# A change to a kernel

A Trainium2 kernel in Tile. Each change is traced through the code before it is run; then its result is given, and at the end why.

## The inputs

From the reference program:

~~~python
D_MODEL = 1024
BATCH = 1
SEQ = 256
DEPTH = 2
HEAD_DIM = 64
A_HEADS = 8
IDX_HEADS = 4
IDX_DIM = 64
TOPK_MAX = 256
B_HEADS = 4
B_VDIM = 2 * HEAD_DIM
D_A = A_HEADS * HEAD_DIM
D_B = B_HEADS * B_VDIM
FFN_HIDDEN = -(-8 * D_MODEL // (3 * 256)) * 256
ROPE_THETA = 10000.0
EPS = 1e-6
DENSE_Q_BLOCK = 128
SPARSE_Q_BLOCK = 32
POS_OFFSET_MAX = 4096
IN_WIDTHS = (D_A, D_A, D_A,
             IDX_HEADS * IDX_DIM, IDX_DIM, IDX_HEADS,
             B_HEADS * 2 * HEAD_DIM, B_HEADS * 2 * HEAD_DIM, D_B,
             2 * D_MODEL)
D_IN = sum(IN_WIDTHS)
kernel_name = "hybrid_dsa_diffattn_gated_swiglu"
_drawn_inputs = setup_inputs
def setup_inputs(seed: int = 0) -> dict:
    key = jax.random.key(seed)
    ks = jax.random.split(key, 20)
    f32 = jnp.float32
    def dense(k, shape, fan_in):
        return jax.random.normal(k, shape, f32) * (fan_in ** -0.5)
    def gain(k, shape):
        return 1.0 + 0.02 * jax.random.normal(k, shape, f32)
    x = jax.random.normal(ks[0], (BATCH, SEQ, D_MODEL), f32)
    offset = jax.random.randint(ks[1], (BATCH, 1), 0, POS_OFFSET_MAX, dtype=jnp.int32)
    positions = (offset + jnp.arange(SEQ, dtype=jnp.int32)[None, :]).astype(jnp.int32)
    return {
        "x": x,
        "positions": positions,
        "attn_norm": gain(ks[2], (DEPTH, D_MODEL)),
        "w_in": dense(ks[3], (DEPTH, D_MODEL, D_IN), D_MODEL),
        "gate_bias": 0.1 * jax.random.normal(ks[4], (DEPTH, 2 * D_MODEL), f32),
        "a_q_norm": gain(ks[5], (DEPTH, HEAD_DIM)),
        "a_k_norm": gain(ks[6], (DEPTH, HEAD_DIM)),
        "idx_k_norm": gain(ks[7], (DEPTH, IDX_DIM)),
        "b_q_norm": gain(ks[8], (DEPTH, HEAD_DIM)),
        "b_k_norm": gain(ks[9], (DEPTH, HEAD_DIM)),
        "diff_lambda": 0.1 * jax.random.normal(ks[10], (DEPTH, 4, HEAD_DIM), f32),
        "b_subln": gain(ks[11], (DEPTH, B_VDIM)),
        "w_up_a": dense(ks[12], (DEPTH, D_A, D_MODEL), D_A),
        "w_up_b": dense(ks[13], (DEPTH, D_B, D_MODEL), D_B),
        "w_out": dense(ks[14], (DEPTH, D_MODEL, D_MODEL), D_MODEL),
        "ffn_norm": gain(ks[15], (DEPTH, D_MODEL)),
        "w_ffn_in": dense(ks[16], (DEPTH, D_MODEL, 2 * FFN_HIDDEN), D_MODEL),
        "w_ffn_out": dense(ks[17], (DEPTH, FFN_HIDDEN, D_MODEL), FFN_HIDDEN),
    }
def setup_inputs(seed=0):
    import zlib
    import numpy as np
    out = dict(_drawn_inputs(seed))
    spreads = {}
    factors = {'a_q_norm': 8.0,
     'a_k_norm': 8.0,
     'idx_k_norm': 3.534,
     'b_q_norm': 3.821,
     'b_k_norm': 3.76,
     'b_subln': 3.839}
    for name, (base, spread) in spreads.items():
        noise = np.random.default_rng([zlib.crc32(name.encode()), seed]).standard_normal(out[name].shape)
        drawn = base * np.exp(spread * noise) if base else spread * noise
        out[name] = __import__('jax').numpy.asarray(drawn.astype(out[name].dtype))
    for name, factor in factors.items():
        out[name] = (out[name] * factor).astype(out[name].dtype)
    return out
~~~

## The kernel

This version passes the check below. Parts that the changes do not touch are left out, as marked.

~~~python
import math
from contextlib import ExitStack
import numpy as np
import concourse.bass as bass
import concourse.tile as tile
from concourse import mybir
from concourse._compat import with_exitstack
F32 = mybir.dt.float32
F32R = mybir.dt.float32r
I32 = mybir.dt.int32
AF = mybir.ActivationFunctionType
ALU = mybir.AluOpType
AX = mybir.AxisListType
PSUM = bass.MemoryType.PSUM
P = 128
S = 256
D = 1024
DEPTH = 2
NT = S // P
FF = 2816
NFI = FF // P
NFO = NFI // 2
EARLY = 3
TAIL = 3
EPS = 1e-6
TOPK = S // 4
NEG = -1.0e30
MARK = -3.0e38
CUT = -1.0e37
A_Q, A_K, A_V = 0, 512, 1024
IDX = 1536
IDXW = 256 + 64 + 4
B_Q, B_K, B_V = IDX + IDXW, IDX + IDXW + 512, IDX + IDXW + 1024
GATE = IDX + IDXW + 1536
LAM_INIT = [0.8 - 0.6 * math.exp(-0.3 * l) for l in range(DEPTH)]
KIND = {"aq": 0, "ak": 1, "ik": 2, "bq": 3, "bk": 4}
DIST = 0
RING = 5
RAWS = 5
PARTS = 1
T2K = 17
BEHIND = -150
STEPS = (2, 3, 4, 6, 7, 8)
A_AT, B_AT = (1, 6), (1, 3)
QK_T, IX_T, SC_AT = 4, 4, 1
WARM = 4
MM = 3
def unit_order():
    o = [("ix", 0), ("ix", 1)]
    def blk(n):
        o.extend([(n, 0), (n, 1)])
    blk("ak")
    o.append(("gA", 0))
    blk("aq"), blk("av")
    o.append(("gA", 1))
    blk("bk")
    o.append(("gA", 2))
    blk("bq"), blk("bv")
    o.append(("gA", 3))
    blk("uA")
    o.extend([("gB", i) for i in range(4)])
    blk("uB")
    o.extend([("wo", i) for i in range(4)])
    for i in range(NFI):
        o.append(("fi", i))
        if i % 2 and 0 <= (i - 3) // 2 < NFO - TAIL:
            o.append(("fo", (i - 3) // 2))
    o.extend([("fo", i) for i in range(NFO - TAIL, NFO)])
    return o
ORDER = unit_order()
PACKED = [u for u in ORDER if u[0] != "ix"]
@with_exitstack
def tile_trunk(ctx, tc, x, positions, wpk, widx, gnorm, gcol, gqk, dlam, subln, const, invf, out):
    nc = tc.nc
    cp = ctx.enter_context(tc.tile_pool(name="cp", bufs=1))
    wp = ctx.enter_context(tc.tile_pool(name="wp", bufs=1))
    pp = ctx.enter_context(tc.tile_pool(name="pp", bufs=1))
    tp = ctx.enter_context(tc.tile_pool(name="tp", bufs=2))
    sp = ctx.enter_context(tc.tile_pool(name="sp", bufs=6))
    ps = ctx.enter_context(tc.tile_pool(name="ps", bufs=4, space=PSUM))
    def small(w, name, tag=None, bufs=6):
        return sp.tile([P, w], F32, name=name, tag=tag or f"s{w}", bufs=bufs)
    def t2k(shape, name, dt=F32):
        return tp.tile(shape, dt, name=name, tag="t2k", bufs=T2K)
    def b8(shape, name, dt=F32):
        return pp.tile(shape, dt, name=name, tag="b8", bufs=5)
    def bank(name):
        return ps.tile([P, 512], F32, name=name, tag="ps", bufs=8)
# ... lines 89 to 99 left out
    def split_half(prio=0):
        i, j = divmod(split[0], 2)
        split[0] += 1
        src, w = seq[i]
        c = slice(j * (w // 2), (j + 1) * (w // 2))
        with tc.high_priority(offset=prio):
            if j == 0:
                ready.append([wp.tile([P, 2048], F32R, name=f"w{h}{i}", tag="w" + h, bufs=RING) for h in "hl"])
            hi, lo = ready[i]
            raw = wp.tile([P, 1024], F32, name=f"raw{i}{j}", tag="raw", bufs=RAWS)[:, :w // 2]
# ... lines 110 to 116 left out
    def ensure(k):
        while split[0] < 2 * min(k + 1, len(seq)):
            split_half(BEHIND)
    def unit(l, name, i, kc, w):
        u = uidx[(l, name, i)]
        ensure(u + DIST)
        return [a[:, :kc * w].rearrange("p (a b) -> p a b", a=kc) for a in ready[u]]
    clock = {"q": 0, "n": 0}
    pend = []
    def later(d, fn):
        clock["n"] += 1
        pend.append((clock["q"] + d, clock["n"], fn))
    def tick():
        clock["q"] += 1
        while True:
            due = sorted([p for p in pend if p[0] <= clock["q"]], key=lambda p: p[:2])
            if not due:
                return
            pend.remove(due[0])
            due[0][2]()
    def thread(steps, start):
        for i, s in steps:
            later(start + i, s)
    def drain():
        while pend:
            tick()
    def mm3(acc, stat, mov, first, last):
        (sh, sl), (mh, ml) = stat, mov
        nc.tensor.matmul(acc, lhsT=sh, rhs=mh, start=first, stop=False)
        nc.tensor.matmul(acc, lhsT=sh, rhs=ml, start=False, stop=False)
        nc.tensor.matmul(acc, lhsT=sl, rhs=mh, start=False, stop=last)
    def tok(xT, kc, t):
        return [a[:, kc, t * P:(t + 1) * P] for a in xT]
    def transposes(b, src, chunks):
        for j, c in enumerate(chunks):
            nc.tensor.transpose(b[:, j * P:(j + 1) * P], src[:, c * P:(c + 1) * P], ident)
    xs = [cp.tile([P, D], F32, name=f"x{t}") for t in range(NT)]
    for c in range(2):
        nc.sync.dma_start(xs[0][:, 512 * c:512 * c + 512], x[0, :P, 512 * c:512 * c + 512])
    cst = cp.tile([P, 3 * P], F32, name="cst")
    ident, cb = cst[:, :P], cst[:, P:3 * P]
    mhalf = cp.tile([P, 8], F32, name="mhalf")
    nc.gpsimd.memset(mhalf, -0.5)
    def gain_row(row, name):
        g = [t2k([P, 512], f"{name}{c}") for c in range(2)]
        for c in range(2):
            nc.sync.dma_start(g[c], gnorm[row:row + 1, 512 * c:512 * c + 512].to_broadcast([P, 512]))
        return g
    junk = cp.tile([P, 512], F32, name="junk")
    def rsqrt(dst, src, n):
        w = dst.shape[-1]
        nc.gpsimd.tensor_scalar(dst, src, 1.0 / n, EPS, ALU.mult, ALU.add)
        nc.gpsimd.tensor_tensor(dst, dst, mhalf[:, :w], ALU.pow)
    def hilo(dh, dl_, src):
        nc.scalar.activation(dh, src, AF.Copy)
        nc.vector.tensor_tensor(dl_, src, dh.bitcast(F32), ALU.subtract)
    def heads(v, n):
        return v.rearrange("p (h d) -> p h d", h=n)
    def halves(v):
        return v.rearrange("p h (two d) -> p h two d", two=2)
    def new_norm(name, g):
        return {"h": {}, "g": g, "name": name, "ss": {},
                "T": (b8([P, 8, S], name + "Th", F32R), b8([P, 8, S], name + "Tl", F32R))}
    def norm_half(N, t, c):
        if t not in N["ss"]:
            N["ss"][t] = small(2, f"{N['name']}ss{t}")
        cs = slice(512 * c, 512 * c + 512)
        nc.scalar.activation(junk, xs[t][:, cs], AF.Square, accum_out=N["ss"][t][:, c:c + 1])
    def norm_sum(N, t):
        N["r", t] = r = small(1, f"{N['name']}r{t}")
        ss = N["ss"][t]
        nc.gpsimd.tensor_tensor(r, ss[:, 0:1], ss[:, 1:2], ALU.add)
        rsqrt(r, r, D)
    def norm_scale(N, t):
        r = N["r", t]
        for c in range(2):
            cs = slice(512 * c, 512 * c + 512)
            N["h"][t, c] = t2k([P, 512], f"{N['name']}h{t}{c}")
            nc.vector.scalar_tensor_tensor(N["h"][t, c], xs[t][:, cs], r, N["g"][c], ALU.mult, ALU.mult)
    def norm_T(N, t):
        for g in range(2):
            b = bank(f"{N['name']}T{t}{g}")
            transposes(b, N["h"][t, g], range(4))
            hilo(*[a[:, 4 * g:4 * g + 4, t * P:(t + 1) * P] for a in N["T"]], heads(b, 4))
    gbc = cp.tile([P, DEPTH, 16], F32, name="gbc")
    def consts_in(l):
        gq = t2k([P, 512], f"gq{l}")[:, :320].rearrange("p (a b) -> p a b", a=5)
        nc.sync.dma_start(gq, gqk[l:l + 1, :].to_broadcast([P, 320]).rearrange("p (a b) -> p a b", a=5))
        sb = cp.tile([P, 1], F32, name=f"sb{l}")
        nc.sync.dma_start(sb, subln[l:l + 1, :].rearrange("o p -> p o"))
        dl = t2k([P, 512], f"dl{l}")
        nc.sync.dma_start(dl[:, :256], dlam[l:l + 1, :].to_broadcast([P, 256]))
        if l == 0:
            nc.sync.dma_start(gbc, gcol)
        return gq, dl, sb
    with tc.manual_schedule(engines={mybir.EngineType.DVE, mybir.EngineType.Activation}):
        idle = t2k([P, 512], "idle")
        nc.vector.memset(idle, 0.0)
        warm = bank("warm")
        for _ in range(WARM):
            nc.tensor.matmul(warm, lhsT=idle[:, :P], rhs=idle, start=True, stop=True)
        posi = cp.tile([P, NT], I32, name="posi")
        nc.scalar.dma_start(posi, positions.rearrange("o (t p) -> p (o t)", p=P))
        ivf = cp.tile([P, 32], F32, name="ivf")
# ... lines 221 to 223 left out
        NA = new_norm("a0", gain_row(0, "ga0"))
# ... lines 225 to 230 left out
        MAGIC = 12582912.0
        posf = cp.tile([P, NT], F32, name="posf")
# ... lines 233 to 239 left out
        av = ang.rearrange("p (t two d) -> p two t d", t=NT, two=2)
# ... lines 241 to 250 left out
        pl = cp.tile([P, NT, 2, 64], F32, name="plain")
# ... lines 252 to 268 left out
    def layer_consts(l, gq, dl, sb):
        nc.gpsimd.tensor_scalar(sb, sb, 1.0 - LAM_INIT[l], None, ALU.mult)
        tabs = []
        for t in range(NT):
            cg = pp.tile([P, 5, 64], F32, name=f"cg{l}{t}", tag=f"cg{t}")
            sg = pp.tile([P, 5, 64], F32, name=f"sg{l}{t}", tag=f"sg{t}")
            nc.gpsimd.tensor_tensor(cg, gq, plain[t][:, 0:1, :].to_broadcast([P, 5, 64]), ALU.mult)
            gv = gq.rearrange("p a (two d) -> p a two d", two=2)
            for half in range(2):
                nc.gpsimd.tensor_tensor(
                    sg[:, :, 32 * half:32 * half + 32], gv[:, :, 1 - half, :],
                    plain[t][:, 1:2, 32 * half:32 * half + 32].to_broadcast([P, 5, 32]), ALU.mult)
            tabs.append((cg, sg))
        dv = dl[:, :256].rearrange("p (a two d) -> p a two d", a=2, two=2)
        pr = heads(dl[:, 256:384], 2)
        nc.vector.tensor_tensor(pr, dv[:, :, 0, :], dv[:, :, 1, :], ALU.mult)
        e2 = cp.tile([P, 2], F32, name=f"e2{l}")
        nc.vector.tensor_reduce(e2, pr, AX.X, ALU.add)
        nlam = cp.tile([P, 1], F32, name=f"nlam{l}")
        def lam():
            tc.keep_in_program_order(nc.scalar.activation(e2, e2, AF.Exp))
            nc.vector.tensor_tensor(nlam, e2[:, 1:2], e2[:, 0:1], ALU.subtract)
            nc.vector.tensor_scalar(nlam, nlam, -LAM_INIT[l], None, ALU.add)
        return tabs, sb, nlam, lam
    lays = [layer_consts(0, *C0), None]
    def rope(dst, src, cg, sg, n, name):
        b = t2k([P, 512], name + "b")[:, :n * 64]
        nc.vector.tensor_tensor(dst, src, cg[:, None, :].to_broadcast([P, n, 64]), ALU.mult)
        nc.vector.tensor_tensor(halves(heads(b, n)), halves(src)[:, :, ::-1, :],
                                halves(sg[:, None, :].to_broadcast([P, n, 64])), ALU.mult)
        nc.vector.tensor_tensor(dst, dst, heads(b, n), ALU.add)
    def qk_finish(acc, l, t, kind, dst, rq=None):
        name = f"{kind}{l}{t}"
        cg, sg = lays[l][0][t]
        i = KIND[kind]
        r = small(8, name + "r") if rq is None else rq
        for h in range(8):
            nc.scalar.activation(junk[:, 64 * h:64 * h + 64], acc[:, 64 * h:64 * h + 64], AF.Square,
                                 accum_out=r[:, h:h + 1])
        rsqrt(r, r, 64)
        if rq is None:
            src = t2k([P, 512], name + "xn")
            nc.vector.tensor_tensor(heads(src, 8), heads(acc, 8), r[:, :, None].to_broadcast([P, 8, 64]), ALU.mult)
        else:
            src = acc
            nc.vector.tensor_scalar(r, r, 0.125, None, ALU.mult)
        q = t2k([P, 512], name + "q")
        rope(heads(q, 8), heads(src, 8), cg[:, i, :], sg[:, i, :], 8, name)
        def fin():
            b = bank(name + "T")
            transposes(b, q, range(4))
            nc.scalar.activation(dst(), heads(b, 4), AF.Copy)
        later(QK_T, fin)
    def idx_finish(acc, l, t, I):
        name = f"ix{l}{t}"
        cg, sg = lays[l][0][t]
        iw = I["iw"][t]
        nc.vector.tensor_scalar(iw, acc[:, 320:324], 0.5, None, ALU.mult)
        r = small(1, name + "r")
        nc.scalar.activation(junk[:, :64], acc[:, 256:320], AF.Square, accum_out=r)
        rsqrt(r, r, 64)
        q = t2k([P, 512], name + "q")
        rope(heads(q[:, :256], 4), heads(acc[:, :256], 4), plain[t][:, 0, :], plain[t][:, 1, :], 4, name)
        kn = q[:, 384:448]
        nc.vector.tensor_scalar(kn, acc[:, 256:320], r, None, ALU.mult)
        rope(heads(q[:, 256:320], 1), heads(kn, 1), cg[:, 2, :], sg[:, 2, :], 1, name + "k")
        nc.vector.tensor_copy(q[:, 320:384], q[:, 256:320])
        def fin():
            b = bank(name + "T")
            transposes(b, q, range(3))
            nc.scalar.activation(I["iqT"][t], heads(b[:, :256], 2), AF.Copy)
            nc.scalar.activation(I["ikT"][:, t * P:(t + 1) * P], b[:, 256:384], AF.Copy)
            later(SC_AT, lambda: indexer(l, t, I))
        later(IX_T, fin)
    def indexer(l, t, I):
        K = (t + 1) * P
        o = S - K
        name = f"sc{l}{t}"
        iqT, ikT, iw, nb = I["iqT"][t], I["ikT"], I["iw"][t], I["nb"][t]
# ... lines 348 to 369 left out
    def qk(st, name, qT, kT, c, K):
        st["d"] = [bank(f"{name}l{j}") for j in range(2)]
        for i in range(2):
            for j in range(2):
                nc.tensor.matmul(st["d"][j][:, i * S:i * S + K], lhsT=qT[64 * j:64 * j + 64, c + i, :],
                                 rhs=kT[64 * j:64 * j + 64, c + i, :K], start=True, stop=True)
    def exps(st, name, c, K, bias, s, rq):
        i = c % 2
        m = t2k([P, 512], name + "m")
# ... lines 379 to 384 left out
        for j in range(2):
            nc.scalar.activation(m[:, j * S:j * S + K], m[:, j * S:j * S + K], AF.Exp, bias=mx[:, j:j + 1],
                                 scale=r[:, j:j + 1], accum_out=s[:, j:j + 1])
        return m
    def pair_steps(st, first, exp_fn, T_fn, pv_fn, fin):
        return [
            (0, lambda: (first(), st["qk"](0), exp_fn(0), exp_fn(1))),
            (STEPS[0], lambda: T_fn(0)),
            (STEPS[1], lambda: (T_fn(1), pv_fn(0))),
            (STEPS[2], lambda: (st["qk"](2), exp_fn(2), exp_fn(3), pv_fn(1))),
            (STEPS[3], lambda: T_fn(2)),
            (STEPS[4], lambda: (T_fn(3), pv_fn(2))),
            (STEPS[5], lambda: (pv_fn(3), fin())),
        ]
    def attn_a(l, t, q, kT, v, nb, yT, rq):
        K = (t + 1) * P
        n = t + 1
        st = {"e": {}, "eT": {}}
        def first():
            st["pv"] = bank(f"Apv{l}{t}")
            st["s"] = small(8, f"As{l}{t}", "As", 2)
        st["qk"] = lambda c: qk(st, f"A{l}{t}{c}", q[t], kT, c, K)
        def exp_fn(c):
            st["e"][c] = exps(st, f"A{l}{t}{c}", c, K, nb[:, :K], st["s"][:, 2 * c:2 * c + 2], rq)
        def T_fn(c):
            b = bank(f"A{l}{t}{c}T")
            e = st["e"].pop(c)
            for j in range(2):
                for k in range(n):
                    nc.tensor.transpose(b[:, (n * j + k) * P:(n * j + k + 1) * P],
                                        e[:, j * S + k * P:j * S + k * P + P], ident)
            eT = t2k([P, 512], f"A{l}{t}{c}eT")
            nc.scalar.activation(eT[:, :2 * K], b[:, :2 * K], AF.Copy)
            st["eT"][c] = eT
        def pv_fn(c):
            eT = st["eT"].pop(c)
            for j in range(2):
                h = 2 * c + j
                for k in range(n):
                    nc.tensor.matmul(st["pv"][:, 64 * h:64 * h + 64],
                                     lhsT=eT[:, (n * j + k) * P:(n * j + k + 1) * P],
                                     rhs=v[:, k, 64 * h:64 * h + 64], start=(k == 0), stop=(k == n - 1))
        def fin():
            r = small(8, f"Ar{l}{t}")
            nc.vector.reciprocal(r, st["s"])
            y = t2k([P, 512], f"Ay{l}{t}")
            nc.vector.tensor_tensor(heads(y, 8), heads(st["pv"], 8), r[:, :, None].to_broadcast([P, 8, 64]), ALU.mult)
            def yt():
                b = bank(f"AyT{l}{t}")
                transposes(b, y, range(4))
                hilo(*[a[:, :, t * P:(t + 1) * P] for a in yT], heads(b, 4))
            later(2, yt)
        return pair_steps(st, first, exp_fn, T_fn, pv_fn, fin)
    def attn_b(l, t, q, kT, v, yT, rq):
        K = (t + 1) * P
        n = t + 1
        o = S - K
        st = {"e": {}, "eT": {}}
        _, sb, nlam, _ = lays[l]
        def first():
            st["pv"] = bank(f"Bpv{l}{t}")
            st["s"] = small(8, f"Bs{l}{t}", "As", 2)
            st["r"] = small(8, f"Br{l}{t}", "Br", 2)
        st["qk"] = lambda c: qk(st, f"B{l}{t}{c}", q[t], kT, c, K)
        def exp_fn(h):
            name = f"B{l}{t}{h}"
            s = st["s"][:, 2 * h:2 * h + 2]
            r = st["r"][:, 2 * h:2 * h + 2]
            e = exps(st, name, h, K, cb[:, o:o + K], s, rq)
            nc.vector.reciprocal(r, s)
            cf = small(1, name + "c", "cf")
            nc.vector.scalar_tensor_tensor(cf, r[:, 1:2], nlam, s[:, 0:1], ALU.mult, ALU.mult)
            nc.vector.scalar_tensor_tensor(e[:, :K], e[:, S:S + K], cf, e[:, :K], ALU.mult, ALU.add)
            st["e"][h] = e
        def T_fn(h):
            b = bank(f"B{l}{t}{h}T")
            transposes(b, st["e"].pop(h), range(n))
            eT = t2k([P, 512], f"B{l}{t}{h}eT")
            nc.scalar.activation(eT[:, :K], b[:, :K], AF.Copy)
            st["eT"][h] = eT
        def pv_fn(h):
            eT = st["eT"].pop(h)
            for k in range(n):
                nc.tensor.matmul(st["pv"][:, P * h:P * h + P], lhsT=eT[:, k * P:(k + 1) * P],
                                 rhs=v[:, k, P * h:P * h + P], start=(k == 0), stop=(k == n - 1))
        def fin():
            name = f"Bf{l}{t}"
            ss = small(4, name + "ss")
            for h in range(4):
                nc.scalar.activation(junk[:, P * h:P * h + P], st["pv"][:, P * h:P * h + P], AF.Square,
                                     accum_out=ss[:, h:h + 1])
            r1 = st["r"].rearrange("p (h c) -> p h c", c=2)[:, :, 0]
            w = small(4, name + "w")
            nc.vector.tensor_tensor(w, ss, r1, ALU.mult)
            nc.vector.tensor_tensor(w, w, r1, ALU.mult)
            rsqrt(w, w, P)
            nc.vector.tensor_tensor(w, w, r1, ALU.mult)
            y = t2k([P, 512], name + "y")
            nc.vector.tensor_tensor(heads(y, 4), heads(st["pv"], 4), w[:, :, None].to_broadcast([P, 4, P]), ALU.mult)
            def yt():
                b = bank(name + "T")
                transposes(b, y, range(4))
                yh, yl = [a[:, :, t * P:(t + 1) * P] for a in yT]
                nc.scalar.activation(yh, heads(b, 4), AF.Copy, scale=sb)
                nc.vector.scalar_tensor_tensor(yl, heads(b, 4), sb, yh.bitcast(F32), ALU.mult, ALU.subtract)
            later(3, yt)
        return pair_steps(st, first, exp_fn, T_fn, pv_fn, fin)
    def by_tok(acc, xT, t, W, k0, nk, first, last):
        for kc in range(nk):
            mm3(acc, tok(xT, k0 + kc, t), [a[:, kc, :] for a in W], first and kc == 0, last and kc == nk - 1)
    def by_feat(acc, W, col, xT, nk):
        for kc in range(nk):
            mm3(acc, [a[:, kc, col:col + P] for a in W], [a[:, kc, :] for a in xT], kc == 0, kc == nk - 1)
    def tok_block(l, name, xT, t, evac, ncol=512, mid=None):
        acc = bank(f"{name}{l}{t}")
        for half in range(2):
            by_tok(acc[:, :ncol], xT, t, unit(l, name, half, 4, ncol), 4 * half, 4, half == 0, half == 1)
            if half == 1:
                evac(acc)
            if ncol == 512 or half == 1:
                tick()
            if half == 0 and mid:
                mid()
    def gate_unit(l, g, i, xT, dst):
        W = unit(l, g, i, 8, 256)
        acc = bank(f"{g}{l}{i}")
        for j in range(2):
            by_feat(acc[:, S * j:S * j + S], W, P * j, xT, 8)
            if j == 1:
                for f in range(2):
                    c = 8 * (g == "gB") + 2 * i + f
                    nc.scalar.activation(dst[:, 2 * i + f, :], acc[:, S * f:S * f + S], AF.Identity,
                                         bias=gbc[:, l, c:c + 1])
            tick()
    def up_unit(l, g, i, yT, evac):
        W = unit(l, g, i, 4, 512)
        for h in range(2):
            acc = bank(f"{g}{l}{i}{h}")
            for j in range(2):
                by_feat(acc[:, S * j:S * j + S], W, P * (2 * h + j), yT, 4)
            evac(4 * i + 2 * h, heads(acc, 2))
            tick()
    for l in range(DEPTH):
        xT = NA["T"]
        I = {"iqT": [pp.tile([P, 2, P], F32, name=f"iqT{l}{t}", tag=f"iqT{t}") for t in range(NT)],
             "ikT": pp.tile([P, S], F32, name=f"ikT{l}", tag="ikT"),
             "iw": [cp.tile([P, 4], F32, name=f"iw{l}{t}") for t in range(NT)],
             "nb": [pp.tile([P, S], F32, name=f"nb{l}{t}", tag=f"nb{t}") for t in range(NT)]}
        KV = [b8([P, 2, 1024], f"KV{i}{l}") for i in range(2)]
        K8 = [a[:, 0].rearrange("p (c k) -> p c k", c=4) for a in KV]
        V8 = [a[:, 1].rearrange("p (t d) -> p t d", t=NT) for a in KV]
        Q = {"aq": {}, "bq": {}}
        def q_dst(kind, t):
            def f():
                Q[kind][t] = t2k([P, 4, P], f"{kind}T{l}{t}")
                return Q[kind][t]
            return f
        def k_dst(i, t):
            return lambda: K8[i][:, :, t * P:(t + 1) * P]
        def k_fin(kind, i, t):
            return lambda acc: qk_finish(acc, l, t, kind, k_dst(i, t))
        RQ = {(kind, t): cp.tile([P, 8], F32, name=f"rq{kind}{l}{t}") for kind in ("aq", "bq") for t in range(NT)}
        def q_fin(kind, t):
            return lambda acc: qk_finish(acc, l, t, kind, q_dst(kind, t), RQ[kind, t])
        def v_fin(i, t):
            return lambda acc: nc.scalar.activation(V8[i][:, t, :], acc, AF.Copy)
        for t in range(NT):
            tok_block(l, "ix", xT, t, lambda acc: idx_finish(acc, l, t, I), IDXW)
            tok_block(l, "ak", xT, t, k_fin("ak", 0, t), mid=(lambda: norm_T(NA, 1)) if t == 0 else None)
        gA = b8([P, 8, S], f"gA{l}")
        gate_unit(l, "gA", 0, xT, gA)
        for t in range(NT):
            tok_block(l, "aq", xT, t, q_fin("aq", t))
        yA = [pp.tile([P, 4, S], F32R, name=f"yA{h}{l}", tag="yT", bufs=2) for h in "hl"]
        for t in range(NT):
            tok_block(l, "av", xT, t, v_fin(0, t))
            if t == 0:
                thread(attn_a(l, 0, Q["aq"], K8[0], V8[0], I["nb"][0], yA, RQ["aq", 0]), A_AT[0])
                thread(attn_a(l, 1, Q["aq"], K8[0], V8[0], I["nb"][1], yA, RQ["aq", 1]), A_AT[1])
        gate_unit(l, "gA", 1, xT, gA)
        for t in range(NT):
            tok_block(l, "bk", xT, t, k_fin("bk", 1, t))
        gate_unit(l, "gA", 2, xT, gA)
        for t in range(NT):
            tok_block(l, "bq", xT, t, q_fin("bq", t))
        yB = []
        for t in range(NT):
            tok_block(l, "bv", xT, t, v_fin(1, t))
            if t == 0:
                lays[l][3]()
                thread(attn_b(l, 0, Q["bq"], K8[1], V8[1], yB, RQ["bq", 0]), B_AT[0])
                thread(attn_b(l, 1, Q["bq"], K8[1], V8[1], yB, RQ["bq", 1]), B_AT[1])
        gate_unit(l, "gA", 3, xT, gA)
        nc.scalar.activation(gA, gA, AF.Sigmoid)
        mg = gA
        def up_a(f, acc):
            nc.vector.tensor_tensor(mg[:, f:f + 2, :], acc, gA[:, f:f + 2, :], ALU.mult)
        for i in range(2):
            up_unit(l, "uA", i, yA, up_a)
        yB += [pp.tile([P, 4, S], F32R, name=f"yB{h}{l}", tag="yT", bufs=2) for h in "hl"]
        gB = b8([P, 8, S], f"gB{l}")
        for i in range(4):
            gate_unit(l, "gB", i, xT, gB)
        drain()
        nc.scalar.activation(gB, gB, AF.Sigmoid)
        mT = [b8([P, 8, S], f"mT{h}{l}", F32R) for h in "hl"]
        def up_b(f, acc):
            m = heads(t2k([P, 512], f"m{l}{f}"), 2)
            nc.vector.tensor_tensor(m, acc, gB[:, f:f + 2, :], ALU.mult)
            nc.vector.tensor_tensor(m, m, mg[:, f:f + 2, :], ALU.add)
            hilo(*[a[:, f:f + 2, :] for a in mT], m)
        for i in range(2):
            up_unit(l, "uB", i, yB, up_b)
        NF = new_norm(f"f{l}", gain_row(DEPTH + l, f"gf{l}"))
        wacc = {}
        for n, (c, k, t) in enumerate(((0, 0, 0), (0, 0, 1), (0, 1, 0), (1, 0, 0), (1, 1, 0), (0, 1, 1), (1, 0, 1), (1, 1, 1))):
            if n == 7:
                norm_T(NF, 0)
            if k == 0:
                wacc[c, t] = bank(f"wo{l}{c}{t}")
            by_tok(wacc[c, t], mT, t, unit(l, "wo", 2 * c + k, 4, 512), 4 * k, 4, k == 0, k == 1)
            if k == 1:
# ... lines 607 to 609 left out
                if c == 1:
                    norm_sum(NF, t)
                    norm_scale(NF, t)
            tick()
        fT = NF["T"]
        aT = {}
        if l + 1 < DEPTH:
            lays[l + 1] = layer_consts(l + 1, *consts_in(l + 1))
        for i in range(EARLY):
            aT[i] = t2k([P, 2, S], f"aT{l}{i}", F32R)
        def early_fin(i, t, acc):
            g = t2k([P, 512], f"sg{l}{i}{t}")
            nc.scalar.activation(g[:, :P], acc[:, :P], AF.Silu)
            nc.vector.tensor_tensor(g[:, P:2 * P], g[:, :P], acc[:, P:2 * P], ALU.mult)
            def fin():
                b = bank(f"aTT{l}{i}{t}")
                transposes(b, g, [1])
                hilo(aT[i][:, 0, t * P:(t + 1) * P], aT[i][:, 1, t * P:(t + 1) * P], b[:, :P])
            later(3, fin)
        for t in range(NT):
            for i in range(EARLY):
                if t == 0 and i == EARLY - 1:
                    norm_T(NF, 1)
                acc = bank(f"fe{l}{i}{t}")
                by_tok(acc[:, :256], fT, t, unit(l, "fi", i, 8, 256), 0, 8, True, True)
                early_fin(i, t, acc)
                tick()
        facc = {}
        def fo_part(s, t, c):
            W = unit(l, "fo", s, 2, D)
            if (t, c) not in facc:
                facc[t, c] = bank(f"fo{l}{t}{c}")
            for kc in range(2):
                a = aT[2 * s + kc]
                mm3(facc[t, c], [a[:, j, t * P:(t + 1) * P] for j in range(2)],
                    [w[:, kc, 512 * c:512 * c + 512] for w in W], s == 0 and kc == 0, s == NFO - 1 and kc == 1)
        for i in range(NFI):
            if i >= EARLY:
                W = unit(l, "fi", i, 8, 256)
                acc = bank(f"fi{l}{i}")
                for j in range(2):
                    by_feat(acc[:, S * j:S * j + S], W, P * j, fT, 8)
                    tick()
                g = t2k([P, 512], f"sg{l}{i}")
                nc.scalar.activation(g[:, :S], acc[:, :S], AF.Silu)
                nc.vector.tensor_tensor(g[:, S:], g[:, :S], acc[:, S:], ALU.mult)
                aT[i] = t2k([P, 2, S], f"aT{l}{i}", F32R)
                hilo(aT[i][:, 0, :], aT[i][:, 1, :], g[:, S:])
            s = (i - 3) // 2
            if i % 2 and 0 <= s < NFO - TAIL:
                for t in range(NT):
                    for c in range(2):
                        fo_part(s, t, c)
                    tick()
        if l + 1 < DEPTH:
            NA = new_norm(f"a{l + 1}", gain_row(l + 1, f"ga{l + 1}"))
        for t in range(NT):
            for c in range(2):
                for s in range(NFO - TAIL, NFO):
                    if t == 1 and c == 1 and s == NFO - 2 and l + 1 < DEPTH:
                        norm_T(NA, 0)
# ... lines 671 to 677 left out
                tick()
            if l + 1 < DEPTH:
                norm_sum(NA, t)
                norm_scale(NA, t)
def pack(w_in, w_up_a, w_up_b, w_out, w_ffn_in, w_ffn_out):
    wpk = np.empty((DEPTH, len(PACKED), P, 2048), np.float32)
    widx = np.empty((DEPTH, 2, P, 4 * IDXW), np.float32)
    col = {"ak": A_K, "aq": A_Q, "av": A_V, "bk": B_K, "bq": B_Q, "bv": B_V, "gA": GATE, "gB": GATE + D}
    def lay(w):
        return w.reshape(w.shape[0] // P, P, w.shape[1]).transpose(1, 0, 2).reshape(P, -1)
    for l in range(DEPTH):
        for h in range(2):
            widx[l, h] = lay(w_in[l, 512 * h:512 * h + 512, IDX:IDX + IDXW])
        for n, (name, i) in enumerate(PACKED):
            if name in ("gA", "gB"):
                w = w_in[l, :, col[name] + 256 * i:col[name] + 256 * i + 256]
            elif name in col:
                w = w_in[l, 512 * i:512 * i + 512, col[name]:col[name] + 512]
            elif name in ("uA", "uB"):
                w = (w_up_a if name == "uA" else w_up_b)[l, :, 512 * i:512 * i + 512]
            elif name == "wo":
                c, k = divmod(i, 2)
                w = w_out[l, 512 * k:512 * k + 512, 512 * c:512 * c + 512]
            elif name == "fi":
                w = np.concatenate([w_ffn_in[l, :, P * i:P * i + P], w_ffn_in[l, :, FF + P * i:FF + P * i + P]], axis=1)
            else:
                w = w_ffn_out[l, 256 * i:256 * i + 256, :]
            wpk[l, n] = lay(w)
    return wpk, widx
def kernel(x, positions, attn_norm, w_in, gate_bias, a_q_norm, a_k_norm, idx_k_norm, b_q_norm, b_k_norm,
           diff_lambda, b_subln, w_up_a, w_up_b, w_out, ffn_norm, w_ffn_in, w_ffn_out):
    import concourse.bacc as bacc
    from concourse.bass_utils import run_bass_kernel_spmd
    f = np.asarray
    wpk, widx = pack(f(w_in), f(w_up_a), f(w_up_b), f(w_out), f(w_ffn_in), f(w_ffn_out))
    i = np.arange(P)
    tri = i[None, :] > i[:, None]
    const = np.zeros((P, 3 * P), np.float32)
    const[:, :P] = np.eye(P)
    const[:, 2 * P:3 * P][tri] = NEG
    invf = (np.float32(1) / (10000.0 ** (np.arange(0, 64, 2) / 64)).astype(np.float32)).astype(np.float32)[None]
    arrays = {
        "x": f(x), "positions": f(positions), "wpk": wpk, "widx": widx,
        "gnorm": np.concatenate([f(attn_norm), f(ffn_norm)], axis=0),
        "gcol": f(gate_bias).reshape(DEPTH, 16, P).transpose(2, 0, 1),
        "gqk": np.concatenate([f(a) for a in (a_q_norm, a_k_norm, idx_k_norm, b_q_norm, b_k_norm)], axis=1),
        "dlam": f(diff_lambda).reshape(DEPTH, 256),
        "subln": f(b_subln), "const": const, "invf": invf,
    }
    arrays = {k: np.ascontiguousarray(v) for k, v in arrays.items()}
    nc = bacc.Bacc("TRN2", target_bir_lowering=False, num_devices=1)
    aps = {k: nc.dram_tensor(k, v.shape, mybir.dt.from_np(v.dtype), kind="ExternalInput").ap()
           for k, v in arrays.items()}
    out = nc.dram_tensor("out", (1, S, D), F32, kind="ExternalOutput").ap()
# ... lines 732 to 737 left out
~~~

## The check

Each version is built for the chip and then run in the instruction-level simulator with its race detector on. The run must end, and the outputs must be finite and agree with the reference within bounds. A version can fail by a data race, a semaphore race, a deadlock, NaN or inf, wrong values, a read of memory that it has not written, or a refusal by the build. The simulator fills memory that was never written with NaN and refuses most reads of bytes that still belong to an earlier tile. Tile gives a tile its slot at its first write; tiles of one tag take their slots in the order in which the code first writes them, while other ready work may be reordered; a deadlock over slots is found when the kernel is built.

## Change 1, to the kernel above

~~~diff
--- before.py
+++ after.py
@@ -18,10 +18,8 @@
 DEPTH = 2
 NT = S // P
 FF = 2816
-NFI = FF // P
-NFO = NFI // 2
-EARLY = 3
-TAIL = 3
+NFO = FF // 256
+TAIL = 2
 EPS = 1e-6
 TOPK = S // 4
 NEG = -1.0e30
@@ -40,37 +38,28 @@
 PARTS = 1
 T2K = 17
 BEHIND = -150
-STEPS = (2, 3, 4, 6, 7, 8)
-A_AT, B_AT = (1, 6), (1, 3)
+STEPS = (3, 4, 6, 8, 9, 11)
+A_AT, B_AT = (1, 7), (1, 3)
 QK_T, IX_T, SC_AT = 4, 4, 1
 WARM = 4
-MM = 3
+MT_AT, FI_AT = 2, 2
 def unit_order():
     o = [("ix", 0), ("ix", 1)]
     def blk(n):
         o.extend([(n, 0), (n, 1)])
-    blk("ak")
-    o.append(("gA", 0))
-    blk("aq"), blk("av")
-    o.append(("gA", 1))
-    blk("bk")
-    o.append(("gA", 2))
-    blk("bq"), blk("bv")
-    o.append(("gA", 3))
-    blk("uA")
-    o.extend([("gB", i) for i in range(4)])
-    blk("uB")
+    blk("ak"), blk("gA0"), blk("aq"), blk("av"), blk("bk"), blk("gA1"), blk("bq"), blk("bv")
+    blk("uA"), blk("gB0"), blk("gB1"), blk("uB")
     o.extend([("wo", i) for i in range(4)])
-    for i in range(NFI):
-        o.append(("fi", i))
-        if i % 2 and 0 <= (i - 3) // 2 < NFO - TAIL:
-            o.append(("fo", (i - 3) // 2))
-    o.extend([("fo", i) for i in range(NFO - TAIL, NFO)])
+    for s in range(NFO):
+        blk(f"fi{s}")
+        if 0 < s <= NFO - TAIL:
+            o.append(("fo", s - 1))
+    o.extend([("fo", s) for s in range(NFO - TAIL, NFO)])
     return o
 ORDER = unit_order()
 PACKED = [u for u in ORDER if u[0] != "ix"]
 @with_exitstack
-def tile_trunk(ctx, tc, x, positions, wpk, widx, gnorm, gcol, gqk, dlam, subln, const, invf, out):
+def tile_trunk(ctx, tc, x, positions, wpk, widx, gnorm, gbias, gqk, dlam, subln, const, invf, out):
     nc = tc.nc
     cp = ctx.enter_context(tc.tile_pool(name="cp", bufs=1))
     wp = ctx.enter_context(tc.tile_pool(name="wp", bufs=1))
@@ -157,11 +146,12 @@
     ident, cb = cst[:, :P], cst[:, P:3 * P]
     mhalf = cp.tile([P, 8], F32, name="mhalf")
     nc.gpsimd.memset(mhalf, -0.5)
-    def gain_row(row, name):
-        g = [t2k([P, 512], f"{name}{c}") for c in range(2)]
-        for c in range(2):
-            nc.sync.dma_start(g[c], gnorm[row:row + 1, 512 * c:512 * c + 512].to_broadcast([P, 512]))
-        return g
+    def row(src, r, c, name):
+        a = t2k([P, 512], name)
+        nc.sync.dma_start(a, src[r:r + 1, 512 * c:512 * c + 512].to_broadcast([P, 512]))
+        return a
+    def gain_row(r, name):
+        return [row(gnorm, r, c, f"{name}{c}") for c in range(2)]
     junk = cp.tile([P, 512], F32, name="junk")
     def rsqrt(dst, src, n):
         w = dst.shape[-1]
@@ -198,7 +188,6 @@
             b = bank(f"{N['name']}T{t}{g}")
             transposes(b, N["h"][t, g], range(4))
             hilo(*[a[:, 4 * g:4 * g + 4, t * P:(t + 1) * P] for a in N["T"]], heads(b, 4))
-    gbc = cp.tile([P, DEPTH, 16], F32, name="gbc")
     def consts_in(l):
         gq = t2k([P, 512], f"gq{l}")[:, :320].rearrange("p (a b) -> p a b", a=5)
         nc.sync.dma_start(gq, gqk[l:l + 1, :].to_broadcast([P, 320]).rearrange("p (a b) -> p a b", a=5))
@@ -206,8 +195,6 @@
         nc.sync.dma_start(sb, subln[l:l + 1, :].rearrange("o p -> p o"))
         dl = t2k([P, 512], f"dl{l}")
         nc.sync.dma_start(dl[:, :256], dlam[l:l + 1, :].to_broadcast([P, 256]))
-        if l == 0:
-            nc.sync.dma_start(gbc, gcol)
         return gq, dl, sb
     with tc.manual_schedule(engines={mybir.EngineType.DVE, mybir.EngineType.Activation}):
         idle = t2k([P, 512], "idle")
@@ -492,9 +479,6 @@
     def by_tok(acc, xT, t, W, k0, nk, first, last):
         for kc in range(nk):
             mm3(acc, tok(xT, k0 + kc, t), [a[:, kc, :] for a in W], first and kc == 0, last and kc == nk - 1)
-    def by_feat(acc, W, col, xT, nk):
-        for kc in range(nk):
-            mm3(acc, [a[:, kc, col:col + P] for a in W], [a[:, kc, :] for a in xT], kc == 0, kc == nk - 1)
     def tok_block(l, name, xT, t, evac, ncol=512, mid=None):
         acc = bank(f"{name}{l}{t}")
         for half in range(2):
@@ -505,24 +489,17 @@
                 tick()
             if half == 0 and mid:
                 mid()
-    def gate_unit(l, g, i, xT, dst):
-        W = unit(l, g, i, 8, 256)
-        acc = bank(f"{g}{l}{i}")
-        for j in range(2):
-            by_feat(acc[:, S * j:S * j + S], W, P * j, xT, 8)
-            if j == 1:
-                for f in range(2):
-                    c = 8 * (g == "gB") + 2 * i + f
-                    nc.scalar.activation(dst[:, 2 * i + f, :], acc[:, S * f:S * f + S], AF.Identity,
-                                         bias=gbc[:, l, c:c + 1])
-            tick()
-    def up_unit(l, g, i, yT, evac):
-        W = unit(l, g, i, 4, 512)
-        for h in range(2):
-            acc = bank(f"{g}{l}{i}{h}")
-            for j in range(2):
-                by_feat(acc[:, S * j:S * j + S], W, P * (2 * h + j), yT, 4)
-            evac(4 * i + 2 * h, heads(acc, 2))
+    def gates(l, g, c, xT, dst):
+        gb = row(gbias, l, 2 * (g == "gB") + c, f"{g}{l}{c}b")
+        for t in range(NT):
+            tok_block(l, f"{g}{c}", xT, t, lambda acc: nc.vector.tensor_tensor(
+                dst[:, t, 512 * c:512 * c + 512], acc, gb, ALU.add))
+    def ups(l, g, c, yT, evac):
+        W = unit(l, g, c, 4, 512)
+        for t in range(NT):
+            acc = bank(f"{g}{l}{c}{t}")
+            by_tok(acc, yT, t, W, 0, 4, True, True)
+            evac(c, t, acc)
             tick()
     for l in range(DEPTH):
         xT = NA["T"]
@@ -551,8 +528,8 @@
         for t in range(NT):
             tok_block(l, "ix", xT, t, lambda acc: idx_finish(acc, l, t, I), IDXW)
             tok_block(l, "ak", xT, t, k_fin("ak", 0, t), mid=(lambda: norm_T(NA, 1)) if t == 0 else None)
-        gA = b8([P, 8, S], f"gA{l}")
-        gate_unit(l, "gA", 0, xT, gA)
+        gA = b8([P, NT, D], f"gA{l}")
+        gates(l, "gA", 0, xT, gA)
         for t in range(NT):
             tok_block(l, "aq", xT, t, q_fin("aq", t))
         yA = [pp.tile([P, 4, S], F32R, name=f"yA{h}{l}", tag="yT", bufs=2) for h in "hl"]
@@ -561,10 +538,9 @@
             if t == 0:
                 thread(attn_a(l, 0, Q["aq"], K8[0], V8[0], I["nb"][0], yA, RQ["aq", 0]), A_AT[0])
                 thread(attn_a(l, 1, Q["aq"], K8[0], V8[0], I["nb"][1], yA, RQ["aq", 1]), A_AT[1])
-        gate_unit(l, "gA", 1, xT, gA)
         for t in range(NT):
             tok_block(l, "bk", xT, t, k_fin("bk", 1, t))
-        gate_unit(l, "gA", 2, xT, gA)
+        gates(l, "gA", 1, xT, gA)
         for t in range(NT):
             tok_block(l, "bq", xT, t, q_fin("bq", t))
         yB = []
@@ -574,27 +550,32 @@
                 lays[l][3]()
                 thread(attn_b(l, 0, Q["bq"], K8[1], V8[1], yB, RQ["bq", 0]), B_AT[0])
                 thread(attn_b(l, 1, Q["bq"], K8[1], V8[1], yB, RQ["bq", 1]), B_AT[1])
-        gate_unit(l, "gA", 3, xT, gA)
         nc.scalar.activation(gA, gA, AF.Sigmoid)
         mg = gA
-        def up_a(f, acc):
-            nc.vector.tensor_tensor(mg[:, f:f + 2, :], acc, gA[:, f:f + 2, :], ALU.mult)
-        for i in range(2):
-            up_unit(l, "uA", i, yA, up_a)
+        def up_a(c, t, acc):
+            cs = slice(512 * c, 512 * c + 512)
+            nc.vector.tensor_tensor(mg[:, t, cs], acc, gA[:, t, cs], ALU.mult)
+        for c in range(2):
+            ups(l, "uA", c, yA, up_a)
         yB += [pp.tile([P, 4, S], F32R, name=f"yB{h}{l}", tag="yT", bufs=2) for h in "hl"]
-        gB = b8([P, 8, S], f"gB{l}")
-        for i in range(4):
-            gate_unit(l, "gB", i, xT, gB)
+        gB = b8([P, NT, D], f"gB{l}")
+        for c in range(2):
+            gates(l, "gB", c, xT, gB)
         drain()
         nc.scalar.activation(gB, gB, AF.Sigmoid)
         mT = [b8([P, 8, S], f"mT{h}{l}", F32R) for h in "hl"]
-        def up_b(f, acc):
-            m = heads(t2k([P, 512], f"m{l}{f}"), 2)
-            nc.vector.tensor_tensor(m, acc, gB[:, f:f + 2, :], ALU.mult)
-            nc.vector.tensor_tensor(m, m, mg[:, f:f + 2, :], ALU.add)
-            hilo(*[a[:, f:f + 2, :] for a in mT], m)
-        for i in range(2):
-            up_unit(l, "uB", i, yB, up_b)
+        def up_b(c, t, acc):
+            cs = slice(512 * c, 512 * c + 512)
+            m = t2k([P, 512], f"m{l}{c}{t}")
+            nc.vector.tensor_tensor(m, acc, gB[:, t, cs], ALU.mult)
+            nc.vector.tensor_tensor(m, m, mg[:, t, cs], ALU.add)
+            def fin():
+                b = bank(f"mT{l}{c}{t}")
+                transposes(b, m, range(4))
+                hilo(*[a[:, 4 * c:4 * c + 4, t * P:(t + 1) * P] for a in mT], heads(b, 4))
+            later(MT_AT, fin)
+        for c in range(2):
+            ups(l, "uB", c, yB, up_b)
         NF = new_norm(f"f{l}", gain_row(DEPTH + l, f"gf{l}"))
         wacc = {}
         for n, (c, k, t) in enumerate(((0, 0, 0), (0, 0, 1), (0, 1, 0), (1, 0, 0), (1, 1, 0), (0, 1, 1), (1, 0, 1), (1, 1, 1))):
@@ -615,51 +596,33 @@
         aT = {}
         if l + 1 < DEPTH:
             lays[l + 1] = layer_consts(l + 1, *consts_in(l + 1))
-        for i in range(EARLY):
-            aT[i] = t2k([P, 2, S], f"aT{l}{i}", F32R)
-        def early_fin(i, t, acc):
-            g = t2k([P, 512], f"sg{l}{i}{t}")
-            nc.scalar.activation(g[:, :P], acc[:, :P], AF.Silu)
-            nc.vector.tensor_tensor(g[:, P:2 * P], g[:, :P], acc[:, P:2 * P], ALU.mult)
+        facc = {}
+        def fi_fin(s, t, acc):
+            g = t2k([P, 512], f"sg{l}{s}{t}")
+            nc.scalar.activation(g[:, :S], acc[:, :S], AF.Silu)
+            nc.vector.tensor_tensor(g[:, S:], g[:, :S], acc[:, S:], ALU.mult)
             def fin():
-                b = bank(f"aTT{l}{i}{t}")
-                transposes(b, g, [1])
-                hilo(aT[i][:, 0, t * P:(t + 1) * P], aT[i][:, 1, t * P:(t + 1) * P], b[:, :P])
-            later(3, fin)
-        for t in range(NT):
-            for i in range(EARLY):
-                if t == 0 and i == EARLY - 1:
-                    norm_T(NF, 1)
-                acc = bank(f"fe{l}{i}{t}")
-                by_tok(acc[:, :256], fT, t, unit(l, "fi", i, 8, 256), 0, 8, True, True)
-                early_fin(i, t, acc)
-                tick()
-        facc = {}
+                b = bank(f"aTT{l}{s}{t}")
+                transposes(b, g, range(2, 4))
+                a = t2k([P, 2, 2, P], f"aT{l}{s}{t}", F32R)
+                hilo(a[:, 0], a[:, 1], heads(b[:, :S], 2))
+                aT[s, t] = a
+            later(FI_AT, fin)
         def fo_part(s, t, c):
             W = unit(l, "fo", s, 2, D)
             if (t, c) not in facc:
                 facc[t, c] = bank(f"fo{l}{t}{c}")
             for kc in range(2):
-                a = aT[2 * s + kc]
-                mm3(facc[t, c], [a[:, j, t * P:(t + 1) * P] for j in range(2)],
+                mm3(facc[t, c], [aT[s, t][:, j, kc] for j in range(2)],
                     [w[:, kc, 512 * c:512 * c + 512] for w in W], s == 0 and kc == 0, s == NFO - 1 and kc == 1)
-        for i in range(NFI):
-            if i >= EARLY:
-                W = unit(l, "fi", i, 8, 256)
-                acc = bank(f"fi{l}{i}")
-                for j in range(2):
-                    by_feat(acc[:, S * j:S * j + S], W, P * j, fT, 8)
-                    tick()
-                g = t2k([P, 512], f"sg{l}{i}")
-                nc.scalar.activation(g[:, :S], acc[:, :S], AF.Silu)
-                nc.vector.tensor_tensor(g[:, S:], g[:, :S], acc[:, S:], ALU.mult)
-                aT[i] = t2k([P, 2, S], f"aT{l}{i}", F32R)
-                hilo(aT[i][:, 0, :], aT[i][:, 1, :], g[:, S:])
-            s = (i - 3) // 2
-            if i % 2 and 0 <= s < NFO - TAIL:
+        for s in range(NFO):
+            for t in range(NT):
+                tok_block(l, f"fi{s}", fT, t, lambda acc: fi_fin(s, t, acc),
+                          mid=(lambda: norm_T(NF, 1)) if s == 0 and t == 0 else None)
+            if 0 < s <= NFO - TAIL:
                 for t in range(NT):
                     for c in range(2):
-                        fo_part(s, t, c)
+                        fo_part(s - 1, t, c)
                     tick()
         if l + 1 < DEPTH:
             NA = new_norm(f"a{l + 1}", gain_row(l + 1, f"ga{l + 1}"))
@@ -682,24 +645,25 @@
 def pack(w_in, w_up_a, w_up_b, w_out, w_ffn_in, w_ffn_out):
     wpk = np.empty((DEPTH, len(PACKED), P, 2048), np.float32)
     widx = np.empty((DEPTH, 2, P, 4 * IDXW), np.float32)
-    col = {"ak": A_K, "aq": A_Q, "av": A_V, "bk": B_K, "bq": B_Q, "bv": B_V, "gA": GATE, "gB": GATE + D}
+    col = {"ak": A_K, "aq": A_Q, "av": A_V, "bk": B_K, "bq": B_Q, "bv": B_V,
+           "gA0": GATE, "gA1": GATE + 512, "gB0": GATE + 1024, "gB1": GATE + 1536}
     def lay(w):
         return w.reshape(w.shape[0] // P, P, w.shape[1]).transpose(1, 0, 2).reshape(P, -1)
     for l in range(DEPTH):
         for h in range(2):
             widx[l, h] = lay(w_in[l, 512 * h:512 * h + 512, IDX:IDX + IDXW])
         for n, (name, i) in enumerate(PACKED):
-            if name in ("gA", "gB"):
-                w = w_in[l, :, col[name] + 256 * i:col[name] + 256 * i + 256]
-            elif name in col:
+            if name in col:
                 w = w_in[l, 512 * i:512 * i + 512, col[name]:col[name] + 512]
             elif name in ("uA", "uB"):
                 w = (w_up_a if name == "uA" else w_up_b)[l, :, 512 * i:512 * i + 512]
             elif name == "wo":
                 c, k = divmod(i, 2)
                 w = w_out[l, 512 * k:512 * k + 512, 512 * c:512 * c + 512]
-            elif name == "fi":
-                w = np.concatenate([w_ffn_in[l, :, P * i:P * i + P], w_ffn_in[l, :, FF + P * i:FF + P * i + P]], axis=1)
+            elif name.startswith("fi"):
+                c = 256 * int(name[2:])
+                w = w_ffn_in[l, 512 * i:512 * i + 512]
+                w = np.concatenate([w[:, c:c + 256], w[:, FF + c:FF + c + 256]], axis=1)
             else:
                 w = w_ffn_out[l, 256 * i:256 * i + 256, :]
             wpk[l, n] = lay(w)
@@ -719,7 +683,7 @@
     arrays = {
         "x": f(x), "positions": f(positions), "wpk": wpk, "widx": widx,
         "gnorm": np.concatenate([f(attn_norm), f(ffn_norm)], axis=0),
-        "gcol": f(gate_bias).reshape(DEPTH, 16, P).transpose(2, 0, 1),
+        "gbias": f(gate_bias),
         "gqk": np.concatenate([f(a) for a in (a_q_norm, a_k_norm, idx_k_norm, b_q_norm, b_k_norm)], axis=1),
         "dlam": f(diff_lambda).reshape(DEPTH, 256),
         "subln": f(b_subln), "const": const, "invf": invf,
~~~

### Trace

**Step 1. Hunks in order.**
- Constants: `NFO = FF // 256` = 11, `TAIL` 3→2, `STEPS = (3, 4, 6, 8, 9, 11)`, `A_AT = (1, 7)`, new `MT_AT, FI_AT = 2, 2`. These move `later` due times.
- `unit_order`: gates become `gA0`, `gA1`, `gB0`, `gB1` and the FFN becomes `fi{s}`, each with two K halves. Touches tags `wh`/`wl`.
- `row` and `gain_row`: bias rows use tag `t2k`; `gbc` goes.
- `gates` and `ups` replace `gate_unit` and `up_unit`: the output is token-major, one PSUM bank per token tile.
- Layer body: gA0 after ak, gA1 after bk, nothing after av or bv. gA and gB become `[P, NT, D]`, tag `b8`.
- `up_b`: transposes m through a bank into `mT` at `MT_AT`.
- FFN: `fi_fin` writes `aT[s, t]` at `FI_AT`; `fo_part(s - 1, ...)` is interleaved.
- `pack` and the host arrays: matching layouts, and `gbias`.

**Step 2. Weights.** Does each unit hold what its reader expects? `tok_block` asks for `unit(l, name, half, 4, 512)`, which is 2048 columns. `pack` for gA0 takes rows 512·i to 512·i+512 and 512 columns at `GATE`, laid out as 4×512. For `fi{s}` it concatenates 256 gate and 256 up columns from the same rows, again 4×512. gA1 starts at GATE+512, and gB0 at GATE+1024, where `GATE + D` used to be. All sizes match.

Order of use: fi0 (0,1), fi1 (0,1), fo0, and so on to fi9, fo8, fi10, fo9, fo10. The loop emits `fo_part(s - 1)` for s = 1 to 9, as `unit_order` does. Within one `tok_block` pair two units are live against `RING = 5`, and four in the ix/ak opening. This closes for the printed lines; the body of `split_half` is partly unseen.

**Step 3. Operand legality.** The gate evacuation is `tensor_tensor(dst[:, t, ...], acc, gb, ALU.add)` on VectorE. It has one PSUM input and one SBUF input with an fp32 SBUF output, inside the Trainium skill's PSUM page limit of one PSUM tensor input. In `fi_fin`, `a[:, 0]` of `[P, 2, 2, P]` is `[P, 2, P]`, and `heads(b[:, :S], 2)` is `[P, 2, P]`. The transposes `range(2, 4)` take g columns 256 to 511, the product half. The weights `aT[s, t][:, j, kc]` are `[P, P]`. All shapes agree.

**Step 4. FFN timing.** Is `aT` assigned before `fo_part` reads it? For s, t=1 let evac be at clock q. The tick after it gives q+1, and the next block's half-0 tick gives q+2, where `fin` fires. `fo_part(s-1)` follows both blocks of s, so it comes later. For the last, s=10, t=1, evac is at q, a tick gives q+1, and the tail runs t=0, c=0 with `aT[9,0]` and `aT[10,0]`, both set. The tick after c=0 gives q+2 and sets `aT[10,1]`, before t=1. The closures receive s and t as parameters, so late binding does no harm.

**Step 5. mT timing.** The last `up_b`, c=1 t=1, is at clock q, due q+2; the tick gives q+1. wo n=0 reads chunks 0–3 of t=0, written two ticks after c=0 t=0. Its tick reaches q+2 and the last transposes run. The first reads of chunks 4–7 at t=0 (n=2) and of t=1 (n=5) follow. Ordered.

**Step 6. Attention B.** Let q1 be the clock after bv t=0. Tile 1 starts at 3, `fin` is at 3+11=14, and `yt` is at 17. bv t=1 gives 2 ticks, uA 4 and gB 8, so 14 ticks in total, and then `drain()` flushes everything before `uB`. `yB +=` executes at q1+6; the earliest B `yt` is at 1+11+3=15, so the list is filled. Fine.

**Step 7. Attention A against uA.** No drain stands before `ups(l, "uA", c, yA, up_a)`, so the tick count must carry it. Let q0 be the clock when `thread(attn_a(...))` is called, after the av t=0 block, whose two ticks are already spent.
- Tile 0: start 1, `fin` at 12, `later(2, yt)` at 14.
- Tile 1: start 7, `fin` at 7+11=18, `yt` at 20.

Ticks after q0 in the new body:
- av t=1: q0+2
- bk t=0, 1: q0+6
- gA1 t=0, 1: q0+10
- bq: q0+14
- bv: q0+18

The gate block that followed bv is gone; only `nc.scalar.activation(gA, gA, AF.Sigmoid)` stands there, with no tick.

`ups` for c=0 therefore begins at q0+18. In that last bv tick `pv_fn(3), fin()` ran and queued `yt` for q0+20.
- t=0: `by_tok(acc, yT, t, W, 0, 4, True, True)` reads `yA[:, kc, 0:128]`, written at 14. Then the tick gives q0+19, and nothing for tile 1's `yt` is due.
- t=1: `by_tok` reads `yA[:, kc, 128:256]` at clock 19. The only writer of those columns is `hilo(*[a[:, :, t * P:(t + 1) * P] for a in yT], ...)` in tile 1's `yt`, not yet issued.
- The tick after it gives q0+20, and `yt` is issued too late.

**Step 8. Does anything rescue the read?** Could an off-by-one in `tick` help? `clock["q"] += 1` comes first, then `p[0] <= clock["q"]`; due 20 fires only at 20. Could the scheduler put the write first? The read precedes the write in code order, so the dependence recorded is write-after-read, which holds the write behind the matmuls. The previous constants gave `yt` at 6+8+2=16 against 20 ticks, so the margin was 4 and is now −1.

What lies in those bytes? yA's first write was tile 0's `yt`, covering columns 0–127 only. In layer 0 the two `yT` slots have had no earlier tile, so columns 128–255 of all four chunks were never written. Those bytes are NaN fill; the matmuls feed `acc`, `mg`, then the output.

**Step 9. Remaining places.** `b8` holds xT hi/lo, KV×2 and gA, which is 5. gB's first write at q0+22 follows the last read of KV0 at q0+18. `t2k` gains one bias row per gate pair, while the tail holds four `aT` tiles instead of six. By a rough count at most about 13 are live in the attention overlap, against 17. `aq` tile 0's transposed q fires in av t=0, before the thread starts. `exps` and `indexer` are partly left out and are not relied on.

**Step 10. Weighing.** The one fault found is certain on every schedule: the uA matmuls for c=0, t=1 in layer 0 read half of `yA` one tick before it is written. No cycle or illegal operand was found ahead of it. The forecast is a read of never-written memory; its NaN could instead be reported as such.

Verdict before the run: it reads memory that it has not written, or goes out of bounds (chance of passing: 4 in 100).

### Result

The version read memory that it had not written, or went out of bounds.

~~~text
RuntimeError: Attempt to read data for sbuf tensor yAh0_699 (id: 125) accessed memory that's uninitialized
~~~

## Trying a fix

Step 7 found it: `yAh0` is the high half of layer 0's `yA`, whose columns 128–255 step 8 calls unwritten. The `7` in `A_AT` is at fault. Tile 1's `yt` must fire by q0+19; starting at 6 gives 6+11+2=19 and keeps the new `STEPS`.

~~~diff
--- before.py
+++ after.py
@@ -40,5 +40,5 @@
 BEHIND = -150
 STEPS = (3, 4, 6, 8, 9, 11)
-A_AT, B_AT = (1, 7), (1, 3)
+A_AT, B_AT = (1, 6), (1, 3)
 QK_T, IX_T, SC_AT = 4, 4, 1
 WARM = 4
~~~

The tick after uA's c=0, t=0 block reaches q0+19 and emits both `hilo` writes before the t=1 matmuls, in both layers, with no tick to spare. Tile 1's query and key chunks are emitted by q0+1, well before 6. Attention tiles 0 and 1 overlap one tick more, so `t2k` rises slightly, roughly 14 of 17. The rest of the new FFN path has likely not been reached in the run, so a hidden fault remains possible. Chance of passing: 88 in 100.

The patched version passed the check.

The pass confirms the cause, and the patch cures it: `yt` is now issued at q0+19, ahead of uA's t=1 read. The `7` is not alone at fault. Of the five ticks that turned the margin of 4 into −1, the last entry of `STEPS`, from 8 to 11, took three, the later start took one, and the read, now at q0+19 instead of q0+20, took one. The patch gives back the one that is needed, and no slack remains. The simulator's pass is not a chip run. The cost is the change's later start for tile 1; the rest of the change, `STEPS` included, stands. "roughly 14 of 17" remains a guess that leans on the partly unseen `exps`; the pass shows only that no slot deadlock arose.

## Why change 1 failed

The deciding rule comes from the code: `tick` runs a step only once its due count is reached, and nothing in the code makes uA's read wait for `yt`. The dependence recorded for a write issued after the read only holds that write behind the read. Before the change only the tick count, with its spare, protected uA's reads of `yA`.

A chip would be harmed too: the uA matmuls for t=1, c=0 would multiply whatever bytes the slot held (not run).

The trace in hindsight. The forecast was right, and step 7 decided it. Step 8 correctly explains why the scheduler cannot rescue the read.

One number in step 9 is false: "gB's first write at q0+22". The gB0 block starts at 22, but its evacuation follows the half-0 tick, so the write is at q0+23; the slot conclusion stands. Step 4 is also wrong in one detail. For s from 1 to 9 the second tick after the t=1 evacuation is the one after `fo_part(s - 1, 0, c)`, not the next block's half-0 tick. `fin` still fires at q+2, before `aT[s, 1]` is read, so its conclusion stands.

Step 2 leans on the partly unseen `split_half`, step 4 leans on the lines left out of the tail loop, and the "about 13" live `t2k` tiles in step 9 is a rough guess. The patched version's pass shows that all three were good enough there, without settling the count. The trace named no second fault, and the patched version showed none.

To carry over. When a change removes or moves blocks that tick a deferred-step clock, or starts the steps later or lengthens them, recount the due tick of each deferred write against the clock at its first read, per token tile and in the consumer's actual loop order.
